# A change to a kernel

A Trainium2 kernel in raw Bass. Each change is traced through the code before it is run; then its result is given, and at the end why.

## The inputs

From the reference program:

~~~python
D_MODEL = 1024
BATCH = 1
SEQ = 256
DEPTH = 1
HEAD_DIM = 64
N_DIFF_HEADS = D_MODEL // 2 // (2 * HEAD_DIM)
DIFF_WIDTH = N_DIFF_HEADS * 2 * HEAD_DIM
N_DIL_HEADS = D_MODEL // 2 // HEAD_DIM
DIL_WIDTH = N_DIL_HEADS * HEAD_DIM
MIX_WIDTH = DIFF_WIDTH + DIL_WIDTH
DIL_PATTERNS = ((128, 1), (512, 4), (2048, 16))
N_BUCKETS = 32
REL_MAX_DIST = 1024
Q_BLOCK = 128
N_EXPERTS = 16
EC_K = 2
D_FF = 256 * ((8 * D_MODEL // 3 + 255) // 256)
NORM_EPS = 1e-6
SUBLN_EPS = 1e-5
NEG = -1e30
DEPTH_2 = 2
GRID_W = 64
CTX_LEN = 256
N_MIXERS = 3
ROPE_THETA = 10000.0
LN_EPS = 1e-5
RMS_EPS = 1e-6
D_FF_2 = 4 * D_MODEL
MLA_HEADS = 8
MLA_Q_RANK = 512
MLA_KV_RANK = 256
MLA_NOPE = 128
MLA_ROPE = 64
MLA_V = 128
NA_HEADS = 16
NA_HEAD_DIM = D_MODEL // NA_HEADS
NA_WIN_ROWS = 8
NA_WIN_COLS = 16
GQA_HEAD_DIM = 128
GQA_Q_HEADS = D_MODEL // GQA_HEAD_DIM
GQA_KV_HEADS = GQA_Q_HEADS // 4
GQA_GROUP = GQA_Q_HEADS // GQA_KV_HEADS
_drawn_inputs = setup_inputs
def setup_inputs(seed=0):
    out = dict(first_inputs(seed))
    for name, value in second_inputs(seed + 1).items():
        if name != "x":
            out[name + "_2"] = value
    return out
def setup_inputs(seed=0):
    import zlib
    import numpy as np
    out = dict(_drawn_inputs(seed))
    spreads = {}
    factors = {'lam_q1': 3.134,
     'lam_q2': 8.0,
     'subln_g': 4.225,
     'norm2_g': 3.586,
     'norm_f_g': 2.85,
     'mla_q_norm_2': 8.0,
     'mla_kv_norm_2': 8.0,
     'na_b_qkv_2': 8.0,
     'na_rpb_2': 8.0}
    for name, (base, spread) in spreads.items():
        noise = np.random.default_rng([zlib.crc32(name.encode()), seed]).standard_normal(out[name].shape)
        drawn = base * np.exp(spread * noise) if base else spread * noise
        out[name] = __import__('jax').numpy.asarray(drawn.astype(out[name].dtype))
    for name, factor in factors.items():
        out[name] = (out[name] * factor).astype(out[name].dtype)
    return out
~~~

## The kernel

This version passes the check below. Parts that the changes do not touch are left out, as marked.

~~~python
from contextlib import ExitStack
import numpy as np
import concourse.bass as bass
from concourse import mybir
F32 = mybir.dt.float32
ALU = mybir.AluOpType
ACT = mybir.ActivationFunctionType
AX = mybir.AxisListType
P = 128
D = 1024
KC = D // P
S = 256
NT = S // P
HD = 64
DIFF_HEADS, DIL_HEADS = 4, 8
HALF_W = D // 2
N_IN = 3 * D
N_EXPERTS = 16
CAP = 2 * S // N_EXPERTS
D_FF = 2816
FCH = D_FF // P
D_FF2 = 4096
MLA_HEADS, Q_RANK, KV_RANK, NOPE, ROPE = 8, 512, 256, 128, 64
NA_HEADS, NA_ROWS, NA_COLS, GRID_W = 16, 8, 16, 64
RPB_W = 2 * NA_COLS - 1
RPB_N = (2 * NA_ROWS - 1) * RPB_W
# ... lines 27 to 31 left out
WIN = 3 * P
ADA_W = N_IN // 8
# ... lines 34 to 62 left out
class Steps:
    def __init__(self, sem, names):
        self.sem, self.names, self.done = sem, list(names), 0
    def __call__(self, name):
        assert self.names[self.done] == name, (self.names[self.done], name)
        self.done += 1
        return 1
    def at(self, name):
        return self.names.index(name) + 1
class Count:
    def __init__(self, sem):
        self.sem, self.n = sem, 0
    def take(self, k):
        self.n += k
        return self.n - k
# ... lines 78 to 80 left out
def build(nc, A):
    ctx = ExitStack()
    with nc.Block(no_gpsimd_drain=True) as block, ctx:
        def sem(name):
            return ctx.enter_context(nc.semaphore(name))
        def sb(name, shape, on=None):
            return (on or ctx).enter_context(nc.sbuf_tensor(name, [P] + list(shape), F32))
        ps = ctx.enter_context(nc.psum_tensor("ps", [P, 8, 512], F32))
# ... lines 89 to 92 left out
        modc = sb("modc", [2, 48, 2])
        small = sb("small", [64])
# ... lines 95 to 114 left out
        ada_done = Count(sem("ada_done"))
        mlp_used = Count(sem("mlp_piece_used"))
        relu_done = Count(sem("relu_done"))
        square_done = Count(sem("square_done"))
# ... lines 119 to 129 left out
        class Loop:
# ... lines 131 to 150 left out
            def feed(self, sp):
                assert fed[0] == self.n0 + SLOTS, (fed[0], self.n0)
                n = len(self.srcs)
                def load(m, i, after, turn):
                    s, value, per = self.used[after]
                    src, cols = self.srcs[i](m)
                    dst = slot(self.n0 + i, cols)
                    if len(src.shape) == 3:
                        dst = dst.rearrange("p (k f) -> p k f", k=src.shape[1])
# ... lines 160 to 169 left out
        def slot(n, cols):
            return ring[:, n % SLOTS, 0:cols]
        def feed(sp, limit=None):
            while fed[0] < len(pieces) and (limit is None or fed[0] < limit):
# ... lines 174 to 178 left out
                src, cols = pieces[n]
                dst = slot(n, cols)
                if len(src.shape) == 3:
                    dst = dst.rearrange("p (k f) -> p k f", k=src.shape[1])
# ... lines 183 to 186 left out
        class Run:
            def __init__(self, jobs, banks=(0, 1, 2, 3)):
                self.jobs, self.banks = jobs, banks
                self.base = job_done.take(len(jobs))
                self.pos, self.count = [], {"act": 0, "dve": 0}
                self.first = {"act": job_act.take(sum(j.on == "act" for j in jobs)),
                              "dve": job_dve.take(sum(j.on == "dve" for j in jobs))}
                for j in jobs:
                    self.count[j.on] += 1
                    self.pos.append(self.count[j.on])
            def out_of(self, eng, i):
                j = self.jobs[i]
                s = job_act if j.on == "act" else job_dve
                eng.wait_ge(s.sem, self.first[j.on] + self.pos[i])
            def finished(self, eng):
                for on, s in (("act", job_act), ("dve", job_dve)):
                    if self.count[on]:
                        eng.wait_ge(s.sem, self.first[on] + self.count[on])
            def pe(self, pe, lo=0, hi=None):
                seen = set()
                for i, j in list(enumerate(self.jobs))[lo:hi]:
                    if i >= len(self.banks):
                        self.out_of(pe, i - len(self.banks))
                    bank = ps[:, self.banks[i % len(self.banks)], :]
                    for (rows, lo, hi), lhsT, rhs, start, stop, tr, piece in j.mms:
                        if piece is not None and piece not in seen:
                            arrived(pe, piece)
                            seen.add(piece)
                        if tr:
                            last = nc.tensor.transpose(bank[0:rows, lo:hi], lhsT, rhs)
                        else:
                            last = nc.tensor.matmul(bank[0:rows, lo:hi], lhsT, rhs, start=start, stop=stop)
                    last.then_inc(job_done.sem, 1)
                    for piece in j.last_of:
                        released[piece] = (job_done.sem, self.base + i + 1)
            def ev(self, eng, on, lo=0, hi=None):
                for i, j in list(enumerate(self.jobs))[lo:hi]:
                    if j.on == on:
                        eng.wait_ge(job_done.sem, self.base + i + 1)
                        s = job_act if on == "act" else job_dve
                        j.evac(ps[:, self.banks[i % len(self.banks)], :]).then_inc(s.sem, 1)
        class Pass(Run):
# ... lines 229 to 234 left out
            def pe(self, pe, free=None, beside=None, lo=0, hi=None):
                depth = len(self.jobs[0].mms)
                for k in range(depth)[lo:hi]:
                    if beside is not None:
                        beside(k)
                    for i, j in enumerate(self.jobs):
                        if k == 0 and free is not None:
                            free(pe, i)
                        _, lhsT, rhs, _, _, _, piece = j.mms[k]
                        if i == 0:
                            arrived(pe, piece)
                        last = nc.tensor.matmul(self.part(i), lhsT, rhs, start=(k == 0 and i % self.per == 0),
                                                stop=(k == depth - 1), skip_group_check=True)
                        if k == depth - 1:
                            last.then_inc(job_done.sem, 1)
                    if self.used is not None:
                        if k < depth - 1:
                            last.then_inc(self.used, 1)
                            released[piece] = (self.used, k + 1)
                        else:
                            released[piece] = (job_done.sem, self.base + len(self.jobs))
            def ev(self, eng, on):
                for i, j in enumerate(self.jobs):
                    if j.on == on:
                        eng.wait_ge(job_done.sem, self.base + (i // self.per + 1) * self.per)
                        j.evac(self.part(i)).then_inc((job_act if on == "act" else job_dve).sem, 1)
# ... lines 261 to 268 left out
            def pe(self, pe, normed):
                for t in range(NT):
                    normed(pe, t)
                    for c in range(KC):
                        last = nc.tensor.transpose(self.part(c)[:, t * P:t * P + P], self.y[:, t, c * P:(c + 1) * P], ident)
                        if t == NT - 1:
                            last.then_inc(job_done.sem, 1)
# ... lines 276 to 293 left out
        def transposes(n, src, dst, scale=None, bias=None):
# ... lines 295 to 302 left out
        class Attention:
# ... lines 304 to 311 left out
            def finished(self, eng):
                eng.wait_ge(out_done.sem, self.b["o"] + len(self.units))
            def pe(self, pe):
                for _ in self.pe_units(pe):
                    pass
# ... lines 317 to 427 left out
        class PairAttention:
            PROBS, TURNS = 3, 3
# ... lines 430 to 435 left out
            def finished(self, eng):
                eng.wait_ge(self.out, len(self.pairs))
# ... lines 438 to 440 left out
            def pe(self, pe):
                last_u = len(self.units) - 1
                def scores(u):
                    if u >= 2:
                        pe.wait_ge(self.top, 2 * (u - 1))
                    for b, lo, hi, lhsT, rhs, start, stop in self.units[u]["scores"]:
                        last = nc.tensor.matmul(ps[:, 2 * (u % 2) + b, lo:hi], lhsT, rhs, start=start, stop=stop,
                                                skip_group_check=True)
                    last.then_inc(self.scored, 1)
                def turn_over(u):
                    for b in range(2):
                        i = 2 * u + b
                        pe.wait_ge(self.scaled, i + 1)
                        if i >= self.TURNS:
                            pe.wait_ge(self.copied, i - self.TURNS + 1)
                        for c in range(4):
                            last = nc.tensor.transpose(ps[:, 4 + i % self.TURNS, c * P:c * P + P],
                                                       self.probs[:, u % self.PROBS, b, c * P:c * P + P], ident)
                        last.then_inc(self.turned, 1)
                def times_values(j):
                    pe.wait_ge(self.copied, 2 * self.per * (j + 1))
                    if j >= 1:
                        pe.wait_ge(self.out, j)
                    for out, lhsT, rhs, start, stop in self.pairs[j]["values"](ps[:, 7, 256 * (j % 2):256 * (j % 2) + S],
                                                                               self.probsT[j % 2]):
                        last = nc.tensor.matmul(out, lhsT, rhs, start=start, stop=stop, skip_group_check=True)
                    last.then_inc(self.valued, 1)
                scores(0)
                scores(1)
                for u in range(len(self.units)):
                    turn_over(u)
                    if u >= self.per and u % self.per == 0:
                        times_values(u // self.per - 1)
                    if u + 2 <= last_u:
                        scores(u + 2)
                times_values(len(self.pairs) - 1)
            def copy(self, act, u, b):
# ... lines 478 to 482 left out
                src = ps[:, 4 + i % self.TURNS, :].rearrange("p (c q) -> p c q", c=4)
                dst = self.probsT[j % 2][:, b, :, t * P:t * P + P]
# ... lines 485 to 520 left out
        class FirstAttention:
# ... lines 522 to 530 left out
            def finished(self, eng):
                eng.wait_ge(self.out, len(self.units))
# ... lines 533 to 535 left out
            def pe(self, pe):
                def scores(u):
# ... lines 538 to 540 left out
                    for t in range(NT):
                        for b in range(2):
                            rows = slice(HD * b, HD * b + HD)
# ... lines 544 to 642 left out
        def rms_act(act, acts, dves, srcs, junk, at):
# ... lines 644 to 647 left out
            act.wait_ge(dves.sem, dves.at("var"))
            nc.scalar.activation(small[:, at:at + len(srcs)], small[:, at:at + len(srcs)], ACT.Sqrt)\
              .then_inc(acts.sem, acts("sd"))
        def rms_dve(dve, acts, dves, groups, at):
# ... lines 652 to 658 left out
            last.then_inc(dves.sem, dves("var"))
            dve.wait_ge(acts.sem, acts.at("sd"))
            link(dve, nc.vector.reciprocal(small[:, at:at + n], small[:, at:at + n]))
        def ln_dve(dve, acts, dves, y, gain, shift, stats, which=""):
# ... lines 663 to 666 left out
            var = stats[:, :, 13:14]
            nc.vector.tensor_scalar(small[:, 40:42], var.rearrange("p t o -> p (t o)"), 1e-5, None, ALU.add)\
              .then_inc(dves.sem, dves("ln_var" + which))
            dve.wait_ge(acts.sem, acts.at("ln_sd" + which))
# ... lines 671 to 678 left out
            last.then_inc(dves.sem, dves("ln_done" + which))
# ... lines 680 to 698 left out
        def fold_ln(dve, fold, kind, ln_layer, layer, which):
            gain = vcol[:, V_LN + 32 * kind + 8 * ln_layer:V_LN + 32 * kind + 8 * ln_layer + 8]
            shift = vcol[:, V_LN + 32 * kind + 16 + 8 * ln_layer:V_LN + 32 * kind + 16 + 8 * ln_layer + 8]
            one_plus_sc = modc[:, layer, 8 * (which + 1):8 * (which + 1) + 8, 0:1].rearrange("p c o -> p (c o)")
            sh = modc[:, layer, 8 * which:8 * which + 8, 0:1].rearrange("p c o -> p (c o)")
            nc.vector.tensor_tensor(fold[:, 0, :], gain, one_plus_sc, ALU.mult)
            link(dve, nc.vector.tensor_tensor(fold[:, 1, :], shift, one_plus_sc, ALU.mult))
            link(dve, nc.vector.tensor_tensor(fold[:, 1, :], fold[:, 1, :], sh, ALU.add))
# ... lines 707 to 726 stand in the diff
            jobs = []
            for b in range(2):
                chunk = 24 * half + 12 * b
                mms = [((P, P * c, P * c + P), rows[:, b, P * c:P * c + P], ident, True, True, True, None) for c in range(3)]
                def ev(bank, chunk=chunk):
                    src = bank[:, 0:ADA_W].rearrange("p (c j s) -> p j c s", c=3, j=4)[:, :, :, 0:2]
                    dst = modc[:, layer, chunk:chunk + 12, :].rearrange("p (j c) s -> p j c s", c=3)
                    add = vcol[:, V_ADA + 48 * layer + chunk:V_ADA + 48 * layer + chunk + 12]\
                        .rearrange("p (j c o) -> p j c o", c=3, o=1).to_broadcast([P, 4, 3, 2])
                    return nc.vector.tensor_tensor(dst, src, add, ALU.add)
                jobs.append(Job(mms, ev, "dve"))
            return jobs
        def mod(layer, which, c, stream):
# ... lines 740 to 744 left out
        def plan_square(w, rows=3):
# ... lines 746 to 767 left out
        table_dram = nc.dram_tensor("bias_table", [12, 512], F32).ap()
        table_rows = nc.dram_tensor("bias_table_rows", [P, 12 * 512], F32).ap()
        first = ExitStack()
# ... lines 771 to 785 left out
        a1 = Steps(sem("p1_act"), ["sq0", "sd", "h1", "silu", "lam"])
        v1 = Steps(sem("p1_dve"), ["zeros", "var", "inv", "h0", "cols", "lamsum", "scp"])
# ... lines 788 to 823 left out
        def _(pe):
# ... lines 825 to 838 left out
            def beside(k):
# ... lines 840 to 846 left out
        def _(sp):
# ... lines 848 to 855 left out
            src = bass.AP(tensor=table_dram.tensor, offset=table_dram.offset, ap=[[0, P], [1, 12 * 512]])
            sp.dma_start(table_rows, src).then_inc(t1, 16)
            sp.wait_ge(t1, 32)
            src = bass.AP(tensor=table_rows.tensor, offset=table_rows.offset + P - 1, ap=[[12 * 512 - 1, P], [512, 12], [1, WIN]])
            sp.dma_start(window[:, :, :], src).then_inc(win_loaded, 16)
            feed(sp)
        @block.scalar
        def _(act):
            def load(dst, src, landed=rows_loaded):
                act.dma_start(dst, src).then_inc(landed, 16)
            load(cst[:, :], A["cst"])
            rows = [("ada_b_2", V_ADA, 96), ("norm1_g", V_N1, 8), ("norm2_g", V_N2, 8), ("c_2", V_C, 8),
# ... lines 868 to 883 left out
            act.wait_ge(v1.sem, v1.at("var"))
# ... lines 885 to 900 left out
        def _(dve):
# ... lines 902 to 908 left out
            nc.vector.tensor_scalar(small[:, 0:NT], small[:, 0:NT], 1.0 / D, 1e-6, ALU.mult, ALU.add)\
              .then_inc(v1.sem, v1("var"))
# ... lines 911 to 956 left out
        def row_out(row, bank, eng):
            src = ps[:, bank, 0:ADA_W]
# ... lines 959 to 963 left out
        def between(act, u):
            if u == KC // 2:
                act.wait_ge(ada_done.sem, ada_base + KC)
# ... lines 967 to 991 left out
        def moe_piece(e, i):
            if i < 2 * KC:
                src = (gate_d, up_d)[i % 2]
# ... lines 995 to 997 left out
            rows = down_d[bass.ds(e * D_FF, D_FF), :].rearrange("(p c) f -> p c f", p=P)
            return rows[:, c:c + n, :], n * D
        def mla_sources():
            dq = A["mla_w_dq_2"].rearrange("l (k p) f -> p (l k) f", p=P)
            uq = A["mla_w_uq_2"].rearrange("l (k p) f -> p (l k) f", p=P)
# ... lines 1003 to 1006 left out
        def plan_mla(ids, *names):
            for name in names:
# ... lines 1009 to 1016 left out
                else:
                    ids[name] = [plan(*src) for src in mla_sources()[name]]
        GROUPS = D_FF2 // (2 * P)
        def mlp_piece(layer, w, g):
            if w == 1:
# ... lines 1022 to 1028 stand in the diff
        def plan_expert(e):
            for i in range(PIECES):
                moe_ids[e, i] = plan(*moe_piece(e, i))
                plan_mla(ids_c, *CTX_AFTER.get((e, i), ()))
# ... lines 1033 to 1049 left out
        plan_mla(ids_x, "dq", "dkv")
        plan_ada(1, 0, 5)
# ... lines 1052 to 1068 stand in the diff
        aff = sb("aff", [NT, 16], keep)
        mid = ExitStack()
# ... lines 1071 to 1075 left out
        top8 = sb("top8", [8], mid)
        slotT = sb("slotT", [NT, 16], mid)
# ... lines 1078 to 1084 stand in the diff
        def out_jobs():
            jobs = []
# ... lines 1087 to 1114 left out
        def _(pe):
            att1.finished(pe)
            pe.wait_ge(a2.sem, a2.at("row2"))
            pe.wait_ge(v2.sem, v2.at("row3"))
            run_ada.pe(pe)
            run_ada.finished(pe)
            pe.wait_ge(v2.sem, v2.at("sub"))
# ... lines 1122 to 1124 left out
            pe.wait_ge(v2.sem, v2.at("h"))
# ... lines 1126 to 1129 left out
            pe.wait_ge(v2.sem, v2.at("aff"))
            run_at.pe(pe)
            pe.wait_ge(v2.sem, v2.at("slot"))
            run_st.pe(pe)
            pe.wait_ge(v2.sem, v2.at("sel"))
# ... lines 1135 to 1139 left out
        def _(act):
            act.wait_ge(ada_done.sem, ada_base + 16)
            row_out(rows0[:, 2, :], 6, "act").then_inc(a2.sem, a2("row2"))
# ... lines 1143 to 1148 stand in the diff
            act.wait_ge(v2.sem, v2.at("lmax"))
            for t in range(NT):
                last = nc.scalar.activation(aff[:, t, :], lg[:, t, :], ACT.Exp, bias=small[:, 50 + t:51 + t],
# ... lines 1152 to 1155 left out
        def _(dve):
            dve.wait_ge(ada_done.sem, ada_base + 16)
            att1.finished(dve)
            row_out(rows0[:, 3, :], 7, "dve").then_inc(v2.sem, v2("row3"))
            link(dve, nc.vector.tensor_tensor(sq[:, :, :], mix[:, :, 0:512], mix[:, :, 0:512], ALU.mult))
            link(dve, nc.vector.reduce_sum(small[:, 24:32], sq[:, :, :].rearrange("p t (h f) -> p (t h) f", f=P), AX.X))
            nc.vector.tensor_scalar(small[:, 24:32], small[:, 24:32], 1.0 / P, 1e-5, ALU.mult, ALU.add)\
              .then_inc(v2.sem, v2("subvar"))
# ... lines 1164 to 1171 left out
            last.then_inc(v2.sem, v2("sub"))
            run_ada.ev(dve, "dve")
            run_ada.finished(dve)
# ... lines 1175 to 1180 stand in the diff
            rms_dve(dve, a2, v2, [(NT, D, 1e-6)], 0)
            for t in range(NT):
                last = nc.vector.tensor_scalar(h[:, t, :], x[:, t, :], small[:, t:t + 1], None, ALU.mult)
            last.then_inc(v2.sem, v2("h"))
            run_h2.ev(dve, "dve")
            nc.vector.memset(sel[:, :, N_EXPERTS:N_EXPERTS + 1, :], 0.0)
            run_r.ev(dve, "dve")
            run_r.finished(dve)
            nc.vector.reduce_max(small[:, 50:52], lg[:, :, :], AX.X, negate=True).then_inc(v2.sem, v2("lmax"))
# ... lines 1190 to 1193 left out
            last.then_inc(v2.sem, v2("aff"))
            run_at.ev(dve, "dve")
            run_at.finished(dve)
            src = affT
            for r in range(CAP // 8):
                dst = work if r % 2 == 0 else maskT
                link(dve, nc.vector.max(top8[0:16, :], src[0:16, :]))
                link(dve, nc.vector.match_replace(dst[0:16, :], top8[0:16, :], src[0:16, :], -1.0))
                src = dst
# ... lines 1203 to 1205 left out
            nc.vector.tensor_scalar(work[0:16, :], affT[0:16, :], -1.0, None, ALU.add).then_inc(v2.sem, v2("slot"))
# ... lines 1207 to 1212 left out
            last.then_inc(v2.sem, v2("sel"))
            run_g.ev(dve, "dve")
        mid.close()
        ln_loaded = Count(sem("ln_loaded"))
        streams = (x, cx)
        def modulated(layer, which, s, dst, off=0):
            y = streams[s]
            return transposes(KC, lambda t, c: y[:, t, c * P:(c + 1) * P], lambda c: dst[:, c, off:off + S],
                              scale=lambda c: mod(layer, which + 1, c, s), bias=lambda c: mod(layer, which, c, s))
        def gate_jobs(layer, which, s, gB, on=None):
            jobs = []
            for half in range(2):
                mms = [((P, c * P, c * P + P), mod(layer, which, 4 * half + c, s).to_broadcast([P, P]), ident,
                        True, True, False, None) for c in range(4)]
                ev, by = turn(0 if on == "act" else half, gB[:, 512 * half:512 * half + 512])
                jobs.append(Job(mms, ev, by))
            return jobs
# ... lines 1230 to 1237 left out
        def square_jobs(oT, where, s, gB):
            jobs = []
            for t in range(NT):
                for half in range(2):
# ... lines 1242 to 1244 left out
                    gate = gB[:, 512 * half:512 * half + 512]
# ... lines 1246 to 1248 left out
        class LatentAttention:
            def __init__(self, s, ids, buf, banks):
# ... lines 1251 to 1276 left out
                def uq(k, lo, n):
                    row = slot(ids["uq"][k // 2], 2 * 1536)[:, (k % 2) * 1536:(k % 2 + 1) * 1536]
# ... lines 1279 to 1309 left out
                self.a = Steps(sem(f"{name}_act"), rms_names(4))
                self.v = Steps(sem(f"{name}_dve"), ["var", "norms"] + ["rope_q"] * (s == 0))
# ... lines 1312 to 1369 left out
            def dve_norm(self, dve):
# ... lines 1371 to 1377 left out
                for t in range(NT):
# ... lines 1379 to 1383 left out
                    src = ckv[:, t, KV_RANK:].rearrange("p (o f) -> p o f", o=1).to_broadcast([P, 2, ROPE])
# ... lines 1385 to 1404 left out
            def pe_q(self, pe, lo=0, hi=None):
                self.run_c.finished(pe)
                self.run_uq.pe(pe, lo, hi)
            def pe_kv(self, pe, lo=0, hi=None):
                self.run_uq.finished(pe)
                self.run_ukv.pe(pe, lo, hi)
# ... lines 1411 to 1433 left out
        gB = view(buf["qpe"], 1, D)[:, 0, :]
        m_relu, m_h1 = view(buf["qT"], 4, 512)[:, 0:2, :], view(buf["qT"], 4, 512)[:, 2:4, :]
        CB = (4, 5, 6, 7)
        lat = LatentAttention(1, ids_c, buf, CB)
# ... lines 1438 to 1443 left out
        ca = Steps(sem("ctx_act"), ["ln_sd", "ln_sd2"])
        cv = Steps(sem("ctx_dve"), ["ln_var", "ln_done", "ln_var2", "ln_done2"])
# ... lines 1446 to 1514 left out
        def expert_act(act, e, beside=None):
# ... lines 1516 to 1524 left out
        def expert_dve(dve, e, beside=None):
            for n, (lo, hi, gate, up) in enumerate(((0, 512, ps[:, 0, :], ps[:, 1, :]),
# ... lines 1527 to 1529 left out
                nc.vector.tensor_scalar(part, part, 1.0, None, ALU.add).then_inc(e_own, 1)
# ... lines 1531 to 1533 left out
                nc.vector.tensor_tensor(part, gate, part, ALU.mult).then_inc(e_own, 1)
# ... lines 1535 to 1551 left out
        def _(pe):
# ... lines 1553 to 1557 left out
            def context(e, i):
# ... lines 1559 to 1562 left out
                elif at == (0, 8):
                    lat.pe_down(pe, 0, NT)
                elif at == (0, 12):
# ... lines 1566 to 1579 stand in the diff
                    next(units)
                    if at == UNITS[-1]:
                        next(units, None)
                elif at == (3, 12):
# ... lines 1584 to 1654 left out
        def _(pool):
            run_g.finished(pool)
            nc.gpsimd.memset(own[:, :, :], 0.0).then_inc(gathered_out, 1)
            with pool.Fori(0, N_EXPERTS) as e:
# ... lines 1659 to 1661 left out
                nc.gpsimd.tensor_copy(own[:, :, CAP:CAP + 1], aff[:, :, bass.ds(e, 1)]).then_inc(own_ready, 1)
                pool.wait_ge(own_ready, e + 1)
                for t in range(NT):
                    mine = own[:, t, 0:CAP].rearrange("p (o s) -> p o s", o=1).to_broadcast([P, 4, CAP])
                    gate = own[:, t, CAP:CAP + 1].rearrange("p (o s) -> p o s", o=1).to_broadcast([P, 4, CAP])
# ... lines 1667 to 1756 left out
        gB = sb("gB", [D], second)
# ... lines 1758 to 1761 left out
        af, vf = Steps(sem("pf_act"), rms_names(NT)), Steps(sem("pf_dve"), ["var", "x0", "x1"])
        @block.scalar
        def _(act):
            act.wait_ge(e_add, N_EXPERTS + 1)
            act.dma_start(lnb[:, 0, :], A["norm_f_g"].partition_broadcast(P)).then_inc(ln_loaded.sem, 16)
# ... lines 1767 to 1772 left out
        def _(dve):
            link(dve, nc.vector.tensor_tensor(fold[:, 0, :], vcol[:, V_NF:V_NF + 8],
                                              modc[:, 0, 8:16, 0:1].rearrange("p c o -> p (c o)"), ALU.mult))
            rms_dve(dve, af, vf, [(NT, D, 1e-6)], 0)
            for t in range(NT):
                nc.vector.tensor_scalar(x[:, t, :], x[:, t, :], small[:, t:t + 1], None, ALU.mult)\
                  .then_inc(vf.sem, vf(f"x{t}"))
# ... lines 1780 to 1797 stand in the diff
                if beside:
                    beside.pe_sum(pe)
# ... lines 1800 to 1803 left out
            def _(act):
                att.finished(act)
                if lnb_free:
                    lnb_free(act)
# ... lines 1808 to 1814 stand in the diff
                if beside:
                    beside.act(act)
            @block.vector
            def _(dve):
                att.finished(dve)
                run_pre.ev(dve, "dve")
# ... lines 1821 to 1830 stand in the diff
                        run_w.ev(dve, "dve", i, i + 1)
                        run_w.out_of(dve, i)
# ... lines 1833 to 1837 left out
            def normed(eng, t):
                eng.wait_ge(v.sem, v.at(f"ln_done{t}"))
            return banks_free, normed
        def mlp(name, layer, s, loop, banks_free, input_normed, prefetch=None, beside=None, tail=None, finish=None):
            st = ExitStack()
            hT = sb(f"{name}_hT", [KC, S], st)
# ... lines 1844 to 1850 stand in the diff
            ln1_loaded = ln_loaded.n
            rb, qb = relu_done.take(GROUPS), square_done.take(GROUPS)
            turns = GROUPS // TURN
# ... lines 1854 to 1867 stand in the diff
                            last = nc.tensor.matmul(ps[:, g % 2, S * fc:S * fc + S], w1[:, k, fc * P:(fc + 1) * P],
                                                    hT[:, k, :], start=(k == 0), stop=(k == KC - 1))
                    return last
                def second(m, g, i, t, half):
                    w2 = slot(loop.n0 + i, 2 * D).rearrange("p (k f) -> p k f", k=2)
# ... lines 1873 to 1877 left out
                with pe.Fori(0, turns - 1) as m:
                    for i, (w, g) in enumerate(ORDER):
                        if w == 1:
                            last = first(m, g, i)
                        else:
                            loop.arrived(pe, m, i)
                            pe.wait_ge(square_done.sem, m * TURN + (qb + g + 1))
# ... lines 1885 to 1892 left out
                for i, (w, g) in enumerate(ORDER):
                    if w == 1:
                        last = first(m, g, i)
                    else:
                        at[g] = i
                        loop.arrived(pe, m, i)
                        pe.wait_ge(square_done.sem, m * TURN + (qb + g + 1))
# ... lines 1900 to 1902 left out
                for half in range(2):
                    for g in range(TURN):
                        last = second(m, g, at[g], 1, half)
# ... lines 1906 to 1911 stand in the diff
                loop.feed(sp)
# ... lines 1913 to 1919 stand in the diff
                banks_free(act)
                for b in range(4):
                    nc.scalar.activation(ps[:, 4 + b, :], cst[:, 0:512], ACT.Identity, scale=0.0)
                act.wait_ge(v.sem, v.at("gain"))
                load_ln(act, 2, layer, lnb)
# ... lines 1925 to 1937 stand in the diff
                    last = ln_gain(dve, x, t)
                last.then_inc(v.sem, v("gain"))
                if tail:
                    fold_ln(dve, fold, 1, layer, layer + 1, 0)
                with dve.Fori(0, turns) as m:
                    for g in range(TURN):
                        dve.wait_ge(relu_done.sem, m * TURN + (rb + g + 1))
                        nc.vector.tensor_tensor(h1[:, g, :, :].rearrange("p a b -> p (a b)"), relu[:, g % 2, :],
# ... lines 1946 to 1951 stand in the diff
                                        gB[:, 512 * half:512 * half + 512]))
# ... lines 1953 to 1958 stand in the diff
                        finish(dve, t)
            st.close()
            def normed(eng, t):
                eng.wait_ge(v.sem, v.at(f"ln_done{t}"))
# ... lines 1963 to 1968 left out
        lat = LatentAttention(0, ids_x, buf, (0, 1, 2, 3))
        ada1_base = ada_done.take(2 * KC)
        rpb_rows = nc.dram_tensor("rpb_rows", [GRID_W, NA_HEADS * RPB_N], F32).ap()
# ... lines 1972 to 1987 left out
        def _(sp):
            feed(sp)
            rpb = A["na_rpb_2"]
            src = bass.AP(tensor=rpb.tensor, offset=rpb.offset, ap=[[0, GRID_W], [1, NA_HEADS * RPB_N]])
            sp.dma_start(rpb_rows, src).then_inc(rpb_stored, 16)
        @block.scalar
# ... lines 1994 to 1999 stand in the diff
            lat.dve_down(dve)
            lat.dve_up(dve)
            lat.att.dve(dve, dve_own, dve_count)
        rows1 = view(buf["qpe"], 2, ADA_W)
        def act_pre(act):
            act.wait_ge(ada_done.sem, ada1_base + KC)
# ... lines 2006 to 2008 left out
        def one_plus(dve, i):
            part = modc[:, 1, 8 * i:8 * i + 8, :]
            link(dve, nc.vector.tensor_scalar(part, part, 1.0, None, ALU.add))
        class SecondHalf:
            def __init__(self):
# ... lines 2014 to 2023 stand in the diff
        banks_free, normed = mixer_end("mla0_end", 0, 0, lat.att, lat.o, buf["qT"], ids_x["o"],
                                       (ada_jobs(1, 0, rows1), act_pre, lambda dve: one_plus(dve, 1)), second_half)
# ... lines 2026 to 2029 left out
        def load_window(act):
            act.wait_ge(rpb_stored, 16)
            for half in range(2):
                src = bass.AP(tensor=rpb_rows.tensor, offset=rpb_rows.offset + 4 * RPB_W + 15 + RPB_W * (1 - half),
                              ap=[[NA_HEADS * RPB_N - 1, GRID_W], [RPB_N, NA_HEADS], [1, NA_WIN]])
                act.dma_start(naw[64 * half:64 * half + 64, :, :], src).then_inc(window_loaded, 16)
# ... lines 2036 to 2038 left out
        class BiasTables:
            def __init__(self):
                self.cleared, self.ready = sem("na_zeros"), sem("na_tables")
            def pool(self, pool):
                banks_free(pool)
                pool.wait_ge(ada_done.sem, ada1_base + 2 * KC)
# ... lines 2045 to 2063 left out
        va = lambda t: (vac if t < NT else va_x)[:, t % NT, :]
        hT2 = sb("na_hT", [KC, 2 * S], st)
# ... lines 2066 to 2072 stand in the diff
        jobs = []
        def na_w(which, k, lo, n):
            piece = slot(id_na[which][k // 2], 2 * D)
# ... lines 2076 to 2079 left out
            def ev(bank, n=n):
                return nc.vector.tensor_scalar(qT[:, n, :], bank[:, 0:S], vc(V_BQKV + n), HD ** -0.5, ALU.add, ALU.mult)
# ... lines 2082 to 2087 left out
        for t in range(2 * NT):
            for half in range(2):
                mms = [((P, 0, 512), hT2[:, k, t * P:(t + 1) * P], na_w(2, k, 512 * half, 512), k == 0, k == KC - 1, False,
                        id_na[2][k // 2]) for k in range(KC)]
                def ev(bank, t=t, half=half):
                    return nc.vector.tensor_tensor(va(t)[:, 512 * half:512 * half + 512], bank,
                                                   vb[:, 512 * half:512 * half + 512], ALU.add)
                jobs.append(Job(mms, ev, "dve", id_na[2] if (t, half) == (3, 1) else ()))
        run_n = Run(jobs + ada_jobs(1, 1, ada_rows), (4, 5, 6, 7, 0, 1, 2, 3))
        @block.tensor
# ... lines 2098 to 2103 stand in the diff
        @block.sync
        def _(sp):
# ... lines 2106 to 2146 left out
        def _(pe):
            run_n.finished(pe)
# ... lines 2149 to 2154 stand in the diff
            att.act(act)
        @block.vector
# ... lines 2157 to 2165 left out
        def finish(dve, t):
            link(dve, nc.vector.tensor_tensor(x[:, t, :], x[:, t, :], lnb[:, 0, :], ALU.mult))
            nc.vector.tensor_tensor(x[:, t, :], x[:, t, :], lnb[:, 1, :], ALU.add).then_inc(out_ready, 1)
# ... lines 2169 to 2197 left out
~~~

## The check

Each version is built for the chip and then run in the instruction-level simulator with its race detector on. The run must end, and the outputs must be finite and agree with the reference within bounds. A version can fail by a data race, a semaphore race, a deadlock, NaN or inf, wrong values, a read of memory that it has not written, or a refusal by the build. The simulator fills memory that was never written with NaN and refuses most reads of bytes that still belong to an earlier tile. The race detector takes semaphore waits and drains, with what follows from them, as order. Queue order serves between TensorE's matmuls and transposes, except in the row-tile case below; on another engine it does not order a compute instruction's write after an earlier compute instruction's read, whatever the distance. It also counts as data races, when nothing orders them, two engines on one PSUM bank and 32-partition quadrant, reads included; two matmuls from different row tiles of one tiling mode into one bank and quadrant; and two Pool instructions in which different Q7 cores both read or both write the same 16 partitions, the cores being counted from each operand's start partition. A wait on an engine's compute instruction covers its earlier compute instructions. Most reads of SBUF or PSUM bytes last written under another tensor's name are refused, padding included.

## Change 1, to the kernel above

~~~diff
--- before.py
+++ after.py
@@ -707,20 +707,21 @@
         def ln_act(act, acts, dves, which=""):
             act.wait_ge(dves.sem, dves.at("ln_var" + which))
             nc.scalar.activation(small[:, 42:44], small[:, 40:42], ACT.Sqrt).then_inc(acts.sem, acts("ln_sd" + which))
+        SPLIT = 12
         ada_w = A["ada_w_2"]
         ada_ids = [[], []]
         def plan_ada(layer, lo, hi):
             for i in range(lo, hi):
                 half, k = divmod(i, KC)
                 ada_ids[layer].append(plan(ada_w[layer, k * P:(k + 1) * P, half * N_IN:(half + 1) * N_IN], N_IN))
-        def ada_piece(pe, layer, i, base, bank0):
+        def ada_piece(pe, layer, i, base, bank0, first=0, last_k=KC - 1):
             n = ada_ids[layer][i]
             k = i % KC
             arrived(pe, n)
             for b in range(8):
                 j = b % 4
                 last = nc.tensor.matmul(ps[32 * j:32 * j + 32, bank0 + b // 4, 0:ADA_W], scp[:, k, :],
-                                        slot(n, N_IN)[:, ADA_W * b:ADA_W * b + ADA_W], start=(k == 0), stop=(k == KC - 1))
+                                        slot(n, N_IN)[:, ADA_W * b:ADA_W * b + ADA_W], start=(k == first), stop=(k == last_k))
             last.then_inc(ada_done.sem, 1)
             released[n] = (ada_done.sem, base + i + 1)
         def ada_jobs(layer, half, rows):
@@ -1022,7 +1023,7 @@
                 return A["mlp_w1_2"][layer].rearrange("(k p) f -> p k f", p=P)[:, :, bass.ds(g * (2 * P), 2 * P)], KC * 2 * P
             return A["mlp_w2_2"][layer, bass.ds(g * (2 * P), 2 * P), :].rearrange("(k p) f -> p k f", p=P), 2 * D
         LEAD, PAIRS = 6, GROUPS // 4
-        CTX_AFTER = {(0, 8): ("dq",), (0, 12): ("dkv",), (1, 4): ("uq",), (1, 12): ("ukv",),
+        CTX_AFTER = {(0, 8): ("dq",), (0, 12): ("dkv",), (1, 3): ("uq",), (1, 10): ("ukv",),
                      (4, 2): ("o0",), (4, 6): ("o1",), (4, 10): ("o2",)}
         MLP_AFTER = {2: (1, 0), 6: (2, 0), 9: (1, 1), 13: (2, 1)}
         ids_c, moe_ids = {}, {}
@@ -1052,17 +1053,32 @@
         plan_mla(ids_x, "uq", "ukv")
         plan_ada(1, 5, 8)
         plan_mla(ids_x, "o")
-        plan_ada(1, 8, 16)
+        plan_ada(1, 8, SPLIT)
         TURN = 4
-        ORDER = [(1, 0), (1, 1), (2, 0), (1, 2), (2, 1), (1, 3), (2, 2), (2, 3)]
+        ORDER = [(1, 0), (1, 1), (1, 2), (1, 3), (2, 0), (2, 1), (2, 2), (2, 3)]
         def plan_mlp(layer):
             return Loop([lambda m, w=w, g=g: mlp_piece(layer, w, m * TURN + g) for w, g in ORDER], GROUPS // TURN)
         mlp_x = plan_mlp(0)
+        plan_ada(1, SPLIT, 16)
         w_qkv = A["na_w_qkv_2"]
         id_na = [[plan(w_qkv[0, 2 * i * P:2 * (i + 1) * P, D * which:D * (which + 1)].rearrange("(k p) f -> p k f", p=P), 2 * D)
                   for i in range(KC // 2)] for which in range(3)]
         id_nao = plan_square(A["na_w_o_2"].rearrange("l (k p) f -> p (l k) f", p=P), 2)
         mlp_n = plan_mlp(1)
+        gate_rows = nc.dram_tensor("gate_rows", [4, D], F32).ap()
+        gate_stored = sem("gate_rows_stored")
+        gate_loaded = Count(sem("gates_loaded"))
+        GATES = ((0, 2), (0, 5), (1, 2), (1, 5))
+        def store_gate(eng, n):
+            layer, which = GATES[n]
+            dst = gate_rows[n:n + 1, :].rearrange("o (c p) -> p (o c)", p=P)
+            src = modc[:, layer, which * KC:which * KC + KC, 0:1].rearrange("p c o -> p (c o)")
+            eng.dma_start(dst, src, allow_slow_non_contiguous=True).then_inc(gate_stored, 16)
+        def load_gate(eng, n, gate):
+            eng.wait_ge(gate_stored, 32 if n < 2 else 64)
+            eng.dma_start(gate[:, :], gate_rows[n:n + 1, :].partition_broadcast(P).rearrange("q o d -> q (o d)"))\
+               .then_inc(gate_loaded.sem, 16)
+            gate_loaded.take(16)
         keep = ExitStack()
         xe = sb("xe", [KC, CAP], keep)
         sel = sb("sel", [NT, N_EXPERTS + 1, CAP], keep)
@@ -1078,7 +1094,7 @@
         junk = view(kTc, 2, D)[:, 1, :]
         scol = sb("scol", [8], mid)
         a2 = Steps(sem("p2_act"), ["row2", "subsd"] + rms_names(NT) + ["ra"])
-        v2 = Steps(sem("p2_dve"), ["row3", "subvar", "sub", "var", "h", "lmax", "aff", "slot", "sel"])
+        v2 = Steps(sem("p2_dve"), ["row3", "subvar", "sub", "mod", "var", "h", "lmax", "aff", "slot", "sel"])
         run_ada = Run(ada_jobs(0, 0, rows0[:, 0:2, :]) + ada_jobs(0, 1, rows0[:, 2:4, :]))
         run_m = Run(transposes(DIFF_HEADS, lambda t, c: mix[:, t, c * P:(c + 1) * P], lambda c: hT[:, c, :],
                                scale=lambda c: scol[:, c:c + 1]))
@@ -1143,6 +1159,9 @@
             act.wait_ge(v2.sem, v2.at("subvar"))
             nc.scalar.activation(small[:, 32:40], small[:, 24:32], ACT.Sqrt).then_inc(a2.sem, a2("subsd"))
             run_m.ev(act, "act")
+            act.wait_ge(v2.sem, v2.at("mod"))
+            store_gate(act, 0)
+            store_gate(act, 1)
             run_o.finished(act)
             rms_act(act, a2, v2, [x[:, t, :] for t in range(NT)], junk, 0)
             run_h2.ev(act, "act")
@@ -1175,6 +1194,7 @@
             for i in (1, 4):
                 part = modc[:, 0, 8 * i:8 * i + 8, :]
                 link(dve, nc.vector.tensor_scalar(part, part, 1.0, None, ALU.add))
+            nc.vector.memset(small[:, 61:62], 0.0).then_inc(v2.sem, v2("mod"))
             run_m.ev(dve, "dve")
             run_o.ev(dve, "dve")
             run_o.finished(dve)
@@ -1566,14 +1586,10 @@
                     lat.pe_down(pe, NT)
                 elif at == (1, 1):
                     lat.pe_norm(pe)
-                elif at == (1, 4):
-                    lat.pe_q(pe, 0, 4)
-                elif at == (1, 7):
-                    lat.run_uq.pe(pe, 4)
-                elif at == (1, 12):
-                    lat.pe_kv(pe, 0, MLA_HEADS)
-                elif at == (1, 15):
-                    lat.run_ukv.pe(pe, MLA_HEADS)
+                elif at == (1, 3):
+                    lat.pe_q(pe)
+                elif at == (1, 10):
+                    lat.pe_kv(pe)
                 elif at == (2, 1):
                     lat.pe_turned(pe)
                 elif at in UNITS:
@@ -1780,18 +1796,16 @@
         def mixer_end(name, layer, s, att, o, oT, where, before=None, beside=None, lnb_free=None):
             pre, act_pre, dve_post = before or ([], None, None)
             run_pre = Run(pre)
-            run_gate = Run(gate_jobs(layer, 2, s, gB), (4, 5))
             run_t = Run(transposes(KC, lambda t, c: o[:, t, c * P:(c + 1) * P], lambda c: oT[:, c, :]) if o is not None else [])
             run_w = Run(square_jobs(oT, where, s, gB), (4, 5, 6, 7))
             a, v = Steps(sem(f"{name}_act"), ["pre", "ln_sd0", "ln_sd1"]), Steps(sem(f"{name}_dve"), ln_names())
+            gate_at = gate_loaded.n
             @block.tensor
             def _(pe):
                 att.finished(pe)
                 pe.wait_ge(a.sem, a.at("pre"))
                 run_pre.pe(pe)
                 run_pre.finished(pe)
-                run_gate.pe(pe)
-                run_gate.finished(pe)
                 run_t.pe(pe)
                 run_t.finished(pe)
                 run_w.pe(pe)
@@ -1808,7 +1822,6 @@
                 load_ln(act, 1, layer, lnb)
                 last = act_pre(act) if act_pre else nc.scalar.activation(small[:, 60:61], zeros[:, 0:1], ACT.Identity)
                 last.then_inc(a.sem, a("pre"))
-                run_gate.ev(act, "act")
                 run_t.ev(act, "act")
                 for t in range(NT):
                     ln_root(act, a, v, t)
@@ -1821,10 +1834,9 @@
                 run_pre.finished(dve)
                 if dve_post:
                     dve_post(dve)
-                run_gate.ev(dve, "dve")
                 run_t.ev(dve, "dve")
                 fold_ln(dve, fold, 0, layer, layer, 3)
-                run_gate.finished(dve)
+                dve.wait_ge(gate_loaded.sem, gate_at)
                 for t in range(NT):
                     for half in range(2):
                         i = 2 * t + half
@@ -1844,7 +1856,6 @@
             relu = sb(f"{name}_relu", [2, 2 * S], st)
             h1 = sb(f"{name}_h1", [TURN, 2, S], st)
             gB = sb(f"{name}_gate", [D], st)
-            run_gate = Run(gate_jobs(layer, 5, s, gB, "act"), (2, 3))
             run_t = Turned(x, lambda c: hT[:, c, :], lambda c: fold[:, 0, c:c + 1], lambda c: fold[:, 1, c:c + 1])
             a, v = Steps(sem(f"{name}_act"), ["ln_sd0", "ln_sd1"]), Steps(sem(f"{name}_dve"), ["gain"] + ln_names())
             used = mlp_used.take(8 * GROUPS // TURN + 2)
@@ -1854,14 +1865,14 @@
             pos = {wg: i + 1 for i, wg in enumerate(ORDER)}
             @block.tensor
             def _(pe):
-                run_gate.pe(pe)
-                run_gate.finished(pe)
                 if beside:
                     pe.wait_ge(beside.rows_out, 1)
                 run_t.pe(pe, input_normed)
                 run_t.finished(pe)
                 def first(m, g, i):
                     n = loop.arrived(pe, m, i)
+                    if g >= 2:
+                        pe.wait_ge(relu_done.sem, m * TURN + (rb + g - 1))
                     w1 = slot(n, KC * 2 * P).rearrange("p (k f) -> p k f", k=KC)
                     for fc in range(2):
                         for k in range(KC):
@@ -1906,6 +1917,8 @@
                     last.then_inc(mlp_used.sem, 1)
                 for g in range(TURN):
                     released[loop.n0 + SLOTS * m + at[g]] = (mlp_used.sem, used + 8 * turns + 2)
+                if beside:
+                    beside.pe_rest(pe)
             @block.sync
             def _(sp):
                 feed(sp)
@@ -1913,7 +1926,7 @@
                 feed(sp)
             @block.scalar
             def _(act):
-                run_gate.ev(act, "act")
+                load_gate(act, 2 * layer + 1, gB)
                 if prefetch:
                     prefetch(act)
                 run_t.ev(act, "act")
@@ -1925,13 +1938,14 @@
                 with act.Fori(0, turns) as m:
                     for g in range(TURN):
                         act.wait_ge(mlp_used.sem, m * 8 + (used + pos[1, g]))
+                        if g >= 2:
+                            act.wait_ge(square_done.sem, m * TURN + (qb + g - 1))
                         nc.scalar.activation(relu[:, g % 2, :], ps[:, g % 2, :], ACT.Relu).then_inc(relu_done.sem, 1)
                 ln_root(act, a, v, 0)
                 ln_root(act, a, v, 1)
             @block.vector
             def _(dve):
                 run_t.ev(dve, "dve")
-                run_gate.finished(dve)
                 run_t.finished(dve)
                 dve.wait_ge(ln_loaded.sem, ln1_loaded)
                 for t in range(NT):
@@ -1946,6 +1960,8 @@
                                                 relu[:, g % 2, :], ALU.mult).then_inc(square_done.sem, 1)
                 dve.wait_ge(v.sem, v.at("gain"))
                 for t in range(NT):
+                    if t == 0:
+                        dve.wait_ge(gate_loaded.sem, gate_loaded.n)
                     for half in range(2):
                         dve.wait_ge(mlp_used.sem, used + 8 * turns + (1 + half) * t)
                         link(dve, gated(ps[:, 4 + 2 * t + half, :], x[:, t, 512 * half:512 * half + 512],
@@ -1953,6 +1969,8 @@
                         last = ln_stats(dve, x, stats, t, half)
                     link(dve, last)
                     ln_norm(dve, a, v, x, stats, t)
+                    if beside and t == NT - 1:
+                        beside.dve_rest(dve)
                     if finish:
                         dve.wait_ge(ln_loaded.sem, ln_loaded.n)
                         dve.wait_ge(v.sem, v.at(f"ln_done{t}"))
@@ -1994,6 +2012,7 @@
         def _(act):
             lat.act_down(act)
             lat.act_up(act)
+            load_gate(act, 0, gB)
             lat.att.act(act)
         @block.vector
         def _(dve):
@@ -2014,10 +2033,20 @@
                 self.rows = ada_rows
                 self.rows_out = sem("ada_rows_out")
             def pe_sum(self, pe):
-                for i in range(KC, 2 * KC):
-                    ada_piece(pe, 1, i, ada1_base, 0)
+                for i in range(KC, SPLIT):
+                    ada_piece(pe, 1, i, ada1_base, 0, 0, SPLIT - KC - 1)
+            def pe_rest(self, pe):
+                for i in range(SPLIT, 2 * KC):
+                    ada_piece(pe, 1, i, ada1_base, 2, SPLIT - KC)
+            def dve_rest(self, dve):
+                dve.wait_ge(ada_done.sem, ada1_base + 2 * KC)
+                dve.wait_ge(self.rows_out, 1)
+                for b in range(2):
+                    row = self.rows[:, b, :]
+                    last = nc.vector.tensor_tensor(row, ps[:, 2 + b, 0:ADA_W], row, ALU.add)
+                last.then_inc(self.rows_out, 1)
             def act(self, act):
-                act.wait_ge(ada_done.sem, ada1_base + 2 * KC)
+                act.wait_ge(ada_done.sem, ada1_base + SPLIT)
                 row_out(self.rows[:, 0, :], 0, "act")
                 row_out(self.rows[:, 1, :], 1, "act").then_inc(self.rows_out, 1)
         second_half = SecondHalf()
@@ -2066,7 +2095,7 @@
         qT = kTc
         vb = gB
         na_loaded = sem("na_loaded")
-        run_tc = Run(modulated(1, 0, 1, hT2, 0))
+        run_tc = Run(modulated(1, 0, 1, hT2, 0), (0, 1))
         run_tx = Turned(x, lambda c: hT2[:, c, S:2 * S], lambda c: fold[:, 0, c:c + 1], lambda c: fold[:, 1, c:c + 1])
         na_gain = sem("na_gain")
         na_lnb = ln_loaded.n
@@ -2098,6 +2127,7 @@
         def _(pe):
             run_tc.pe(pe)
             run_tc.finished(pe)
+            pe.wait_ge(second_half.rows_out, 2)
             run_tx.pe(pe, normed)
             run_tx.finished(pe)
             run_n.pe(pe)
@@ -2149,6 +2179,10 @@
             att.pe(pe)
         @block.sync
         def _(sp):
+            run_n.finished(sp)
+            store_gate(sp, 2)
+            store_gate(sp, 3)
+            load_gate(sp, 2, gB)
             feed(sp)
         @block.scalar
         def _(act):
~~~

### Trace

1. The hunks in order.
   - `ada_piece` gains `first`, `last_k`; `SPLIT = 12`.
   - `CTX_AFTER` moves "uq" to (1,3) and "ukv" to (1,10); the expert `context` calls move to match.
   - `plan_ada(1, 8, 16)` splits into 8..12 before `mlp_x` and 12..16 after it; `ORDER` becomes four w1 pieces, then four w2.
   - New DRAM `gate_rows` [4, 1024], `gate_stored`, `gate_loaded`, `store_gate`, `load_gate`.
   - `v2` gains "mod"; ScalarE stores gates 0 and 1; VectorE memsets `small[:, 61:62]`.
   - `mixer_end` and `mlp` lose `run_gate`; gates come by DMA into `gB`.
   - `first` waits on `relu_done`; the relu loop waits on `square_done`.
   - `pe_rest`, `dve_rest` use banks 2 and 3; `run_tc` uses banks (0, 1); the PE waits `rows_out` 2.
   - The sync block in the neighbourhood attention stores gates 2 and 3 and loads gate 2.

2. Split accumulation. `pe_sum` runs i = 8..11, k = 0..3, with start at k = 0 and stop at k = 3 (`SPLIT - KC - 1` = 3). `pe_rest` runs i = 12..15, k = 4..7, with start at k = 4 (`SPLIT - KC` = 4) and stop at `KC - 1` = 7. `ada_done` reaches `ada1_base + 12`, then `+ 16`. `row_out` copies banks 0 and 1 to rows after 12; `dve_rest` adds banks 2 and 3 after 16. Each matmul writes `scp`'s columns into 32 partitions; any rows outside those written hold what banks 2 and 3 held. The layout is the same in both halves, and `ada_jobs` selects `[..., 0:2]`. The rows never selected could matter if NaN, but banks 2 and 3 were used by earlier work on all partitions (`first` does not touch them; square jobs and attention did). If scp has 32 columns the whole is written anyway: `ps[32*j:32*j+32]` as an output requires M = 32. So all 128 partitions are written.

3. Banks 2 and 3 at `pe_rest`: does anything else in `mlp` use them? `first` uses `g % 2`, banks 0 and 1; `second` uses 4..7. `run_t` is a `Turned` whose banks are left out; `run_t.finished` precedes. On the PE, `pe_rest` comes after all. Before `dve_rest`, the VectorE waits `ada1_base + 16`. The next reader or writer of banks 2, 3 is `run_tx` after `pe.wait_ge(second_half.rows_out, 2)`, and `run_tc` is confined to (0, 1). `rows_out` has increments from ScalarE (1) then VectorE (2), the VectorE one after its own wait for 1, so ordered. Closed.

4. Who else waits on `ada1_base + 2 * KC`? `BiasTables.pool` does: `pool.wait_ge(ada_done.sem, ada1_base + 2 * KC)`, with `banks_free(pool)`. In the earlier code this said rows were summed; now it comes later. Could the Pool hold something `mlp` needs? Its place is left out; the pieces arrive by sync feed, and nothing printed in `mlp` waits on its `ready`. Closed as far as printed.

5. Feed and release order. Ring order is now ada 8..11, `mlp_x` loop, ada 12..15, `w_qkv`. In the `mlp` sync block: `feed(sp)`, `loop.feed(sp)`, `feed(sp)`. `Loop.feed` asserts `fed[0] == self.n0 + SLOTS`, and `SLOTS` = 8 pieces per turn is implied by `loop.n0 + SLOTS * m`. The first `feed` stops where released is unknown or at the loop's marker; the piece count before the loop lies at a different offset, but slot indices are modulo. `pe_rest` sets `released` for 12..15 at trace time in the PE block, before the sync block is traced, so `feed(sp)` after the loop can plan pieces past them. Each `released` of loop pieces names `mlp_used` total, incremented by the last `second` instructions before `pe_rest`. So pieces 12..15 load into loop slots freed, and `pe_rest` waits on `arrived`. No cycle: the release does not depend on `pe_rest`.

6. `ORDER` with turns. pos: w1 g = 0..3 at 1..4; w2 at 5..8. PE trip m: first(0), first(1), then first(2) waits `relu_done ≥ 4m + rb + 1`, met by relu of g = 0; first(3) waits `rb + 2`. For g = 0 of turn m+1, bank 0 was read by relu g = 2 of turn m; the PE has waited `square_done` for g = 2 through `second`, after relu. Closed. ScalarE g = 2 waits `square_done ≥ qb + 4m + 1`, since relu slot 0 is read by square g = 0. For g = 0 of m+1, `mlp_used ≥ 8(m+1)+1` follows `first` of the next turn, after second g = 3, which waited square 4. Closed. VectorE square g of m+1 writes `h1[:, g]`, read by `second` g of m; relu g of m+1 follows `mlp_used` past second of m, provided those second matmuls precede on the PE, which they do. In the last turn the half-1 matmuls run later in the tail, with no further writes of h1. `used` count per turn is 8, unchanged. The final-turn wait values are `at[g]`, taken from ORDER. Closed.

7. Gate stores. `store_gate` source is modc layer 0, chunks 16..23 and 40..47; stream 0. VectorE writes modc through `run_ada.ev`, then `one_plus` on parts 1 and 4. The memset carries "mod"; a wait on it covers VectorE's earlier instructions by the check's rule. `act` waits `v2.at("mod")`. `Steps` order: sub, mod, var: VectorE increments in that order. Is `small[:, 61:62]` used by others? Printed uses stop at 60:61. The DMA destination `"o (c p) -> p (o c)"` is 128 by 8, legal though slow.

8. `load_gate` n = 0 waits 32; n = 1 waits 32; n = 2 and 3 wait 64. `gate_stored` gets 16 from each of two stores on ScalarE, then 16 from each on SP. Waiting 32 requires both of the first pair; SP's pair must not be able to meet it earlier. SP's stores follow `run_n.finished(sp)`, long after the ScalarE waits for 32, ordered through `rows`, `x` and run_n. Closed.

9. `load_gate(act, 0, gB)` sits before `lat.att.act(act)`, after `act_up`. gB is `view(buf["qpe"], 1, D)` in the printed context line; for s = 0 the wrapper gB may be different. `rows1 = view(buf["qpe"], 2, ADA_W)` also takes qpe in the same phase. With `gB = view(buf["qpe"], 1, D)[:, 0, :]`, does the attention still read qpe after act_up? The question falls away, because the name is rebound: `gB = sb("gB", [D], second)` comes later, and `mixer_end` takes that one. The same stack's `lnb` is already DMA-written by ScalarE after `e_add`, earlier than this load, so reuse of expert memory is ordered. `rows1` in qpe is disjoint.

10. `gate_loaded` counts. Load 0 gives 16, taken before `mixer_end` is built, so `gate_at` is 16. Load 1 is traced in the scalar block before VectorE reads `gate_loaded.n` = 32. Load 2 gives 48 for the second mixer, load 3 gives 64. Load 1 is issued after ScalarE's `ln_root` for t = 1, which follows VectorE's wait for 16, so no later increment meets an earlier wait. That position also puts the write of `{name}_gate` after attention and `run_w`.

11. Load 2 overwrites `vb = gB`. Its readers are the VectorE jobs of `run_n`, and `run_n.finished(sp)` precedes. Does SP blocking there starve `run_n` of pieces? An earlier sync block stands ahead of it, and the slots of the Q and K pieces are freed by the loop and `pe_rest`, traced before; the feed line there is left out. No cycle appears in the printed lines.

12. Removed `run_gate` waits. In `mixer_end` the PE keeps `att.finished`, `a.at("pre")` and `run_pre.finished` before banks 0 to 3 and 4 to 7. In `mlp`, `rows_out` 1 still guards banks 0 and 1, and `run_t.finished` precedes `first`. Closed.

13. Expert context: all of `pe_q` at (1,3) fills four banks and then waits for evacuation. Formerly the same wait stood at (1,7), before piece 15 closed the expert's gate and up sums, so the evacuations cannot depend on expert 1's sums. `pe_kv` at (1,10) likewise already waited at (1,12). The pieces are planned at the same moved places.

14. No fault stands. The riskiest access is `dve_rest` reading banks 2 and 3 beside the next phase's PE work; `pe.wait_ge(second_half.rows_out, 2)` and the banks (0, 1) of `run_tc` close it. The unseen feed and evacuation lines leave some doubt; a pass is forecast.

Verdict before the run: it passes the check (chance of passing: 77 in 100).

### Result

The version passed the check. It also gave the right result on a Trainium2 chip.

## Why change 1 passed

A near version failed with a data race:

~~~text
PsumBankConflict: PSUM bank conflict (core 0): PE WRITE(ps) and the earlier Activation READ(ps) both use PSUM bank 0, partitions 0-31, and nothing orders them: the earlier instruction is Activation instruction #320 and engine PE is only synchronized with Activation instructions through #313.
Prior Instruction I-7752 : ACT Activation wait:S[mlp_piece_used]>=R[Activation_tmp_7749] out=[dt.float32@mlp_x_relu_set:[[1024, 128], [1, 512]]] in=[dt.float32@ps_set:[[4096, 128], [1, 512]], 0, 1, 0] func=ActivationFunctionType.Relu  update:S[relu_done]++1
[cut]
~~~

From that version to this one:

~~~diff
--- before.py
+++ after.py
@@ -1872,4 +1872,6 @@
                 def first(m, g, i):
                     n = loop.arrived(pe, m, i)
+                    if g >= 2:
+                        pe.wait_ge(relu_done.sem, m * TURN + (rb + g - 1))
                     w1 = slot(n, KC * 2 * P).rearrange("p (k f) -> p k f", k=KC)
                     for fc in range(2):
@@ -1937,4 +1939,6 @@
                     for g in range(TURN):
                         act.wait_ge(mlp_used.sem, m * 8 + (used + pos[1, g]))
+                        if g >= 2:
+                            act.wait_ge(square_done.sem, m * TURN + (qb + g - 1))
                         nc.scalar.activation(relu[:, g % 2, :], ps[:, g % 2, :], ACT.Relu).then_inc(relu_done.sem, 1)
                 ln_root(act, a, v, 0)
~~~

The place most easily broken is bank reuse under the new `ORDER`. `first` writes `ps[:, g % 2, ...]`, so group 2 refills bank 0, which the `ACT.Relu` of group 0 reads. The old order put `(2, 0)` ahead of `(1, 2)`. The PE therefore waited on `square_done` for group 0, a square that itself waits on that relu, before it wrote bank 0 again. The new order runs all four `first` groups in a row, and that chain is gone.

`pe.wait_ge(relu_done.sem, m * TURN + (rb + g - 1))` replaces it: 4m + rb + 1 for group 2 and 4m + rb + 2 for group 3.

The near version lacked this line. Its message names a PE write and Activation #320, a Relu read of `ps` into `mlp_x_relu`, in bank 0, with the PE synchronized only through #313. The rule comes from the check and the message. The Trainium skill's PSUM page agrees: a TensorE write against a ScalarE read of one bank and quadrant at the same time raises an error on the chip.

The other added line, `act.wait_ge(square_done.sem, m * TURN + (qb + g - 1))`, keeps relu group 2 from overwriting `relu[:, 0, :]` before the square of group 0 has read it. That second race is not run by itself.

The trace in hindsight. The forecast was right. Step 6 decided it: it closes bank reuse and relu-slot reuse with the two added waits. Step 14 ranks `dve_rest` riskier.

False, step 6: "first(3) waits `rb + 2`"; the value is 4m + rb + 2. In the same step, "`mlp_used ≥ 8(m+1)+1`" leaves out the base `used`. The "half-1 matmuls" of the tail are the t = 1 matmuls of both halves, as `second(m, g, at[g], 1, half)` shows, and `at[g]` holds piece indices, not wait values.

False, step 2: the square jobs printed, `run_w` in `mixer_end`, run on banks (4, 5, 6, 7), not on 2 and 3. False, step 7: the layer 0 parts 1 and 4 are raised by the inline loop `for i in (1, 4)`; `one_plus` writes layer 1.

Unsupported, step 5: "Each `released` of loop pieces names `mlp_used` total". The printed line covers only `at[g]`, the four w2 pieces, with `used + 8 * turns + 2` = used + 34. The four w1 releases are on left-out lines.

Steps 3, 4, 5, 9, 11 and 13 rested partly on left-out lines: `Turned` banks, the Pool block's place, feed, the stack of `lnb`, expert evacuation. Step 2's 32 columns of `scp` were inferred. The pass settles these doubts for the simulator, and the correct chip result was reported separately.

To carry over. When a change reorders pipeline stages that share two alternating PSUM banks or SBUF slots, check which stage's wait had ordered each refill after the last read. Confirm that a wait that covers that reader, directly or through another engine's wait on it, or, where the reader is on the refilling engine itself, an explicit drain, still precedes the refill, separately for each buffer.
